# A change to a kernel

A Trainium2 kernel in Tile. Each change is traced through the code before it is run; then its result is given, and at the end why.

## The inputs

From the reference program:

~~~python
D_MODEL = 1024
BATCH = 1
SEQ = 512
DEPTH = 1
A_HEADS = 8
A_HEAD_DIM = 64
A_WIDTH = A_HEADS * A_HEAD_DIM
MOBA_BLOCK = 256
MOBA_TOPK = 3
MOBA_QCHUNK = 32
ROPE_THETA = 10000.0
B_HEADS = 4
B_HEAD_DIM = 128
B_WIDTH = B_HEADS * B_HEAD_DIM
MLSTM_CHUNK = 64
CONV_WIDTH = 4
D_FF = ((8 * D_MODEL + 3 * 256 - 1) // (3 * 256)) * 256
NORM_EPS = 1e-6
IN_SIZES = [A_WIDTH, A_WIDTH, A_WIDTH,
            2 * B_WIDTH,
            B_WIDTH, B_WIDTH,
            B_HEADS, B_HEADS,
            D_MODEL, D_MODEL]
IN_WIDTH = sum(IN_SIZES)
IN_SPLITS = [int(s) for s in np.cumsum(IN_SIZES)[:-1]]
CHUNK = 64
QBLK = 128
A_QBLK = CHUNK
HEAD_DIM = 64
A_DIM = A_HEADS * HEAD_DIM
IDX_HEADS = 8
IDX_DIM = 64
TOPK_MAX = 256
B_HEADS_2 = 8
B_DIM = B_HEADS_2 * HEAD_DIM
C_HEADS = 4
C_HEAD_DIM = 128
C_DIM = C_HEADS * C_HEAD_DIM
N_MEM = 256
N_BRANCH = 3
D_FF_2 = ((8 * D_MODEL // 3 + 255) // 256) * 256
REL_BUCKETS = 32
REL_MAX_DIST = 128
EPS = 1e-6
N_IN = sum(SPLIT_SIZES)
def setup_inputs(seed=0):
    out = dict(first_inputs(seed))
    for name, value in second_inputs(seed + 1).items():
        if name != "x":
            out[name + "_2"] = value
    return out
def setup_inputs(seed=0):
    import zlib
    import numpy as np
    out = dict(_drawn_inputs(seed))
    spreads = {}
    factors = {'b_igate': 64.0,
     'mlstm_norm_g': 3.429,
     'b_gate_2': 8.0,
     'g_mem_2': 8.0,
     'g_mix_post_2': 3.449,
     'g_ffn_pre_2': 3.342,
     'g_ffn_post_2': 16.196,
     'rel_bias_2': 4.226}
    for name, (base, spread) in spreads.items():
        noise = np.random.default_rng([zlib.crc32(name.encode()), seed]).standard_normal(out[name].shape)
        drawn = base * np.exp(spread * noise) if base else spread * noise
        out[name] = __import__('jax').numpy.asarray(drawn.astype(out[name].dtype))
    for name, factor in factors.items():
        out[name] = (out[name] * factor).astype(out[name].dtype)
    return out
~~~

## The kernel

This version passes the check below. Parts that the changes do not touch are left out, as marked.

~~~python
import math
from contextlib import ExitStack
import numpy as np
import concourse.bass as bass
import concourse.tile as tile
from concourse import mybir
F32 = mybir.dt.float32
F32R = mybir.dt.float32r
BF16 = mybir.dt.bfloat16
AF = mybir.ActivationFunctionType
ALU = mybir.AluOpType
AX = mybir.AxisListType
PSUM = bass.MemoryType.PSUM
DRAM = bass.MemoryType.DRAM
P = 128
S = 512
D = 1024
KD = D // P
NT = S // P
# ... lines 20 to 24 left out
NEG = -1.0e30
SENT = -3.0e38
INADM = -2.0e38
VEC_ORDER = (("norm_mix_g", 8), ("norm_ffn_g", 8), ("norm_final_g", 8), ("mlstm_norm_g", 4),
             ("conv_w", 32), ("g_mix_pre_2", 8), ("b_gate_2", 24), ("g_mem_2", 8),
             ("g_mix_post_2", 8), ("g_ffn_pre_2", 8), ("g_ffn_post_2", 8))
VOFF, _o = {}, 0
for _n, _w in VEC_ORDER:
    VOFF[_n] = _o
    _o += _w
NVEC = _o
def weight_plan():
    plan = []
    def fm(name, mat, cols, r0=0, kt=8):
        n = len(cols) // P
        L = kt * P
        step = 2 if kt == 4 else 1
        for i in range(0, n, step):
            blocks = [(r0, kt, cols[j * P:(j + 1) * P]) for j in range(i, min(i + step, n))]
            plan.append((name, mat, L, blocks))
    def tm(name, mat, cols):
        w = len(cols) // 2
        for c in range(2):
            cc = cols[c * w:(c + 1) * w]
            for r0 in (0, 512):
                plan.append((name, mat, 4 * w, [(r0, 4, cc)]))
    def rg(a, n):
        return list(range(a, a + n))
    def seven(name, mat, gate, up):
        plan.append((name, mat, 4 * P, [(0, 4, up), (512, 4, up), (0, 4, gate), (512, 4, gate)]))
    def ffn(name, up, down):
        f0 = 0
        for np_ in FF_PARTS:
            cols = []
            for j in range(f0, f0 + np_):
                gate, lin = rg(j * P, P), rg(DFF + j * P, P)
                if name in SEVEN and j >= SEVEN[name]:
                    seven(name + "_7", up, gate, lin)
                else:
                    fm(name + "_up", up, gate + lin)
            fm(name + "_dn", down, rg(0, D), r0=f0 * P, kt=np_)
            f0 += np_
    w = "w_in"
    tm("va", w, rg(1024, 512))
    for c in range(4):
        fm("ka", w, rg(512 + P * c, P))
        fm("qa", w, rg(P * c, P))
    fm("qkb", w, rg(1536, 1024))
    tm("vb", w, rg(2560, 256) + rg(3584, 4) + rg(2816, 256) + rg(3588, 4))
    fm("ob", w, rg(3072, 512))
    for g in range(2):
        fm("ga", w, rg(3592 + 512 * g, 512))
        fm("pa", "w_proj_a", rg(512 * g, 512), kt=4)
    for g in range(2):
        fm("gb", w, rg(4616 + 512 * g, 512))
        fm("pb", "w_proj_b", rg(512 * g, 512), kt=4)
    fm("wo", "w_out", rg(0, D))
    ffn("f1", "w_gate_up", "w_down")
    m = "w_mem_kv_2"
    fm("mk", m, rg(0, 512))
    tm("mv", m, rg(512, 512))
    w = "w_in_2"
    fm("iq", w, rg(1536, 512) + rg(2048, 64) + rg(2048, 64))
    tm("av", w, rg(1024, 512) + rg(2112, 8))
    fm("cq", w, rg(3656, 512))
    fm("bk", w, rg(2632, 512))
    fm("bq", w, rg(2120, 512))
    tm("bv", w, rg(3144, 512))
    for g in range(2):
        fm("gc", w, rg(4168 + 2048 + 512 * g, 512))
        fm("uc", "w_up_c_2", rg(512 * g, 512), kt=4)
    for c in range(4):
        fm("ak", w, rg(512 + P * c, P))
        fm("aq", w, rg(P * c, P))
    for g in range(2):
        fm("gb2", w, rg(4168 + 1024 + 512 * g, 512))
        fm("ub", "w_up_b_2", rg(512 * g, 512), kt=4)
    for g in range(2):
        fm("ga2", w, rg(4168 + 512 * g, 512))
        fm("ua", "w_up_a_2", rg(512 * g, 512), kt=4)
# ... lines 105 to 111 stand in the diff
DSA_C = 0
CUT = 2
NSPLIT = 6
NPT = 5
JOIN_AT = (2, 3) + (3, 3, 3, 4, 4, 4, 5, 5)
FIN_AT = (1, 1, 2, 2, 3, 3, 4, 4, 5, 5)
TOKEN_MAJOR = ("va", "vb", "mv", "av", "bv")
LNEXP = "natural_log_exp_and_others"
EXPTANH = "exp_and_others"
SILU = "silu_and_others"
class Build:
    def __init__(self, tc, ctx, ins, out):
        self.tc, self.nc, self.ins, self.out = tc, tc.nc, ins, out
        self.table = None
        self.sb = ctx.enter_context(tc.tile_pool(name="sb", bufs=1))
        self.ps = ctx.enter_context(tc.tile_pool(name="ps", bufs=1, space=PSUM))
        self.dr = ctx.enter_context(tc.tile_pool(name="dr", bufs=1, space=DRAM))
        self.cnt = 0
        self.hooks = []
        self.hold = 0.0
        self.later = []
        self.evq = []
        self.active = []
        self.strict = None
        self.deep = False
    def load_table(self, name, *after):
        with ExitStack() as order:
            for i in after:
                order.enter_context(self.tc.issue_after(i))
            self.table = self.nc.scalar.preload_act_table_set(name).ins
    def load_lnexp(self, *after):
        self.load_table(LNEXP, *after)
    def act(self, out, in_, func, **kw):
        if func in (AF.Exp, AF.Ln, AF.Tanh):
            with self.tc.issue_after(self.table):
                r = self.nc.scalar.activation(out, in_, func, **kw)
            self.last_exp = r.ins
            return r
        return self.nc.scalar.activation(out, in_, func, **kw)
    def act_group(self, calls, func):
        with self.tc.issue_after(self.last_exp):
            for out, in_, kw in calls:
                r = self.nc.scalar.activation(out, in_, func, **kw)
        self.load_lnexp(r.ins)
        self.hold = 1.1
    def t(self, tag, shape, dt=F32, bufs=1):
        self.cnt += 1
        return self.sb.tile(shape, dt, tag=tag, name=f"{tag}_{self.cnt}", bufs=bufs)
    def bank(self, tag, bufs):
        self.cnt += 1
        return self.ps.tile([P, 512], F32, tag=tag, name=f"p{tag}_{self.cnt}", bufs=bufs)
# ... lines 163 to 171 stand in the diff
        return self.t("tmp", shape or [P, S], dt, bufs=4)
    def sm(self, w):
        return self.t("small", [P, w], F32, bufs=24)
    def start(self, gen, rate=1):
        self.active.append([gen, rate, 0.0])
    def pe(self, r):
        if self.strict is not None:
            if self.strict != "start":
                self.tc.add_manual_dep(r.ins, self.strict.name, mybir.DependencyInfo(
                    mybir.DependencyClass.NoSync, mybir.DependencyReason.DATA), reason="issue order")
            self.strict = r.ins
        return r
    def mm(self, *args, **kw):
        return self.pe(self.nc.tensor.matmul(*args, **kw))
    def pump(self, amount=1.0):
        if self.hold > 0.0:
            self.hold -= amount
            return
        for a in list(self.active):
            a[2] += a[1] * amount
            while a[2] >= 1.0:
                a[2] -= 1.0
                try:
                    next(a[0])
                except StopIteration:
                    self.active.remove(a)
                    break
    def finish(self, gen):
        for a in list(self.active):
            if a[0] is gen:
                for _ in gen:
                    pass
                self.active.remove(a)
    def init_weights(self):
        self.halves = []
        off = 0
        self.chunks = []
        tail = []
        for ci, (name, mat, L, blocks) in enumerate(weight_plan()):
            H = len(blocks)
            seven = name.endswith("_7")
            self.chunks.append((off, H, L, seven))
            if seven:
                piece = lambda ps: [(name, ci, q, L, 4, P) for q in ps]
                self.halves += piece(HEAD) + tail + piece(MID)
                tail = piece(TAIL)
            else:
                self.halves += tail + [(name, ci, j, L, kt, len(cols)) for j, (r0, kt, cols) in enumerate(blocks)]
                tail = []
            off += P * H * L
        self.raw = {}
        self.split = {}
        at = lambda name: [i for i, h in enumerate(self.halves) if h[0] == name]
        self.place = {}
        for ids in (at("wo2")[KD - NWO:], at("f2_up")[:NUP], at("f2_dn")[-NDN:]):
            self.place.update(zip(ids, ("Yh", "Yl", "Y", "G")))
        self.wi = 0
        self.next_dma = 0
        self.next_sum = 0
        self.next_split = 0
    def emit_dma(self):
        ci = self.next_dma
        if ci >= len(self.chunks):
            return
        off, H, L, seven = self.chunks[ci]
        src = self.ins["wts"][off:off + P * H * L].rearrange("(p f) -> p f", p=P)
        if seven:
            self.seven_raw(ci, src, L)
            return
        r = self.t("raw", [P, H * L], F32, bufs=2)
        for w in self.pieces(ci, H * L):
            self.nc.sync.dma_start(r[:, w], src[:, w])
        self.raw[ci] = r
        self.next_dma += 1
    def seven_sums(self, ci):
        nc = self.nc
        off, H, L, seven = self.chunks[ci]
        src = self.ins["wts"][off:off + P * H * L].rearrange("(p f) -> p f", p=P)
        s1, s3, a22 = [self.t(tag, [P, L], F32, bufs=n) for tag, n in (("PT", NPT), ("PT", NPT), ("P", 5))]
        nc.sync.dma_start(s3, src[:, 2 * L:3 * L])
        nc.sync.dma_start(s1, src[:, L:2 * L])
        nc.gpsimd.dma_start(s3, src[:, 0:L], accum_op=ALU.add)
        nc.gpsimd.dma_start(s1, src[:, 0:L], accum_op=ALU.add)
        nc.sync.dma_start(a22, src[:, L:2 * L])
        self.raw[ci] = {"1": s1, "3": s3, "22": a22}
    def seven_raw(self, ci, src, L):
        r = self.t("raw", [P, 2 * L], F32, bufs=2)
        self.nc.sync.dma_start(r, src[:, 2 * L:4 * L])
        self.raw[ci].update({"11": r[:, 0:L], "12": r[:, L:2 * L]})
        self.next_dma += 1
    def seven_piece(self, ci, piece):
        raw = self.raw[ci]
        if piece not in raw:
            s = raw[piece] = self.t("T", [P, 4 * P], F32, bufs=2)
            a, b = ("1", "11") if piece == "2" else ("2", "12")
            self.nc.vector.tensor_add(s, raw[a], raw[b])
        return raw[piece]
    @staticmethod
    def pieces(ci, n):
        m = n // (4 if ci < 1 else 2 if ci < 2 else 1)
        return [slice(a, a + m) for a in range(0, n, m)]
    def emit_split(self):
        i = self.next_split
        if i >= len(self.halves):
            return
        name, ci, j, L, kt, w = self.halves[i]
        while self.next_dma <= min(ci + 1, len(self.chunks) - 1):
            while self.next_sum <= min(self.next_dma + 1, len(self.chunks) - 1):
                if self.chunks[self.next_sum][3]:
                    self.seven_sums(self.next_sum)
                self.next_sum += 1
            self.emit_dma()
        parts = []
        seven = self.chunks[ci][3]
        n = kt if seven else (kt + CUT - 1) // CUT
        place = self.place.get(i)
        if place in ("Yh", "Yl"):
            kept = self.t(place, [P, 2, L], F32R)
        for k0 in range(0, kt, n):
            m = min(n, kt - k0) * w
            if place is None:
                hi = self.t("whi", [P, m], F32R, bufs=NSPLIT)
                lo = self.t("wlo", [P, m], F32R, bufs=NSPLIT)
            elif place in ("Yh", "Yl"):
                hi, lo = kept[:, 0, k0 * w:k0 * w + m], kept[:, 1, k0 * w:k0 * w + m]
            else:
                hi, lo = self.t(place, [P, m], F32R, bufs=4), self.t(place, [P, m], F32R, bufs=4)
            r = self.seven_piece(ci, j) if seven else self.raw[ci][:, j * L + k0 * w:j * L + k0 * w + m]
            self.nc.scalar.copy(hi, r)
            self.nc.vector.tensor_sub(lo, r, hi.bitcast(F32))
            parts += [(hi[:, a:a + w], lo[:, a:a + w]) for a in range(0, m, w)]
        self.split[i] = parts
        self.next_split += 1
    def next_half(self, expect, ahead=None):
        i = self.wi
        name, ci, j, L, kt, w = self.halves[i]
        assert name == expect, (name, expect)
        if ahead is None and self.deep:
            cost = lambda k: 0 if k in self.place else 1 if self.halves[k][0].endswith("_7") else CUT
            n, ahead = cost(i), 0
            while i + ahead + 1 < len(self.halves) and n + cost(i + ahead + 1) <= NSPLIT and \
# ... lines 313 to 318 stand in the diff
            self.emit_split()
        self.wi += 1
        return self.split.pop(i)
    def done_tile(self, evac):
        self.evq.append(evac)
        if self.hooks:
            self.hooks.pop(0)()
        if not self.hooks:
            while self.evq:
                self.evq.pop(0)()
        for e in self.later:
            e[0] -= 1
        while self.later and self.later[0][0] <= 0:
            self.later.pop(0)[1]()
    def fm_tile(self, ws, rhs_hi, rhs_lo, cols):
        N = cols.stop - cols.start
        ps = self.bk_d()[:, 0:N]
        mm = self.mm
        for k, (hi, lo) in enumerate(ws):
            xh, xl = rhs_hi(k)[:, cols], rhs_lo(k)[:, cols]
            mm(ps, hi, xh, start=(k == 0), stop=False)
            mm(ps, hi, xl, start=False, stop=False)
            mm(ps, lo, xh, start=False, stop=(k == len(ws) - 1))
            self.pump(N / 4096.0)
        return ps
    def fm(self, name, rhs_hi, rhs_lo, evac, N=S):
        ps = self.fm_tile(self.next_half(name), rhs_hi, rhs_lo, slice(0, N))
        self.done_tile(lambda: evac(ps))
    def seven_prep(self, u, th, tl, src, g):
        nc = self.nc
        lo, hi = slice(0, 256), slice(256, 512)
        x = {}
        for i, (d, w) in enumerate(((0, lo), (4, lo), (4, hi))):
            x[("11", "21", "22")[i]] = [lambda k, p=p, d=d, w=w: u[p][:, k + d, w] for p in range(2)]
        for i in range(4):
            x["t%d" % (i + 1)] = [lambda k, p=p, i=i: p(k)[i * len(p(k)) // 4][:, i % (4 // len(p(k))), :]
                                  for p in (th, tl)]
        def step(k):
            a, b = self.tmp(), self.tmp()
            self.act(a, src(k), AF.Copy, scale=g(k))
            self.act(b, src(k + 4), AF.Copy, scale=g(k + 4))
            t = self.t("M4", [P, 4, 256])
            nc.vector.tensor_sub(t[:, 0, :], a[:, lo], a[:, hi])
            nc.vector.scalar_tensor_tensor(t[:, 1, :], t[:, 0, :], -1.0, b[:, hi], op0=ALU.mult, op1=ALU.subtract)
            nc.vector.tensor_sub(t[:, 2, :], b[:, hi], a[:, hi])
            nc.vector.scalar_tensor_tensor(t[:, 3, :], t[:, 1, :], -1.0, b[:, lo], op0=ALU.mult, op1=ALU.subtract)
            nc.scalar.copy(th(k)[0], t)
            n = 4 // len(tl(k))
            for i, d in enumerate(tl(k)):
                w = slice(i * n, (i + 1) * n)
                nc.vector.tensor_sub(d, t[:, w, :], th(k)[0][:, w, :].bitcast(F32))
        self.seeded = self.bk_o()
        nc.tensor.matmul(self.seeded, self.zb, self.zb[:, None, :].to_broadcast([P, 4, P]), start=True, stop=True)
        return x, [lambda k=k: step(k) for k in range(4)]
    def seven(self, name, x, pairs, evac):
        nc = self.nc
        def product(ps, b, start=False):
            hi, lo = x[b]
            kw = dict(skip_group_check=True)
            for k, (wh, wl) in enumerate(self.next_half(name)):
                self.mm(ps, wh, hi(k), start=start and k == 0, stop=False, **kw)
                self.mm(ps, wh, lo(k), start=False, stop=False, **kw)
                self.mm(ps, wl, hi(k), start=False, stop=k == 3, **kw)
        def head(q):
            q["g0"], q["c0"] = self.bk_s()[:, 0:256], self.bk_d()[:, 0:256]
            q["g1"] = self.seeded[:, 256 * (q["j"] % 2):256 * (q["j"] % 2) + 256]
            q["u2"], q["u4"] = [self.t(tag, [P, 256]) for tag in (("sc2", "sc3")[q["j"] % 2], "sc1")]
            product(q["g0"], "11", True)
        def seed(q):
            nc.scalar.copy(q["g1"], q["g0"])
        def mid(q):
            product(q["c0"], "t3", True)
            product(q["g1"], "t2")
            nc.scalar.copy(q["u2"], q["g1"])
            product(q["g0"], "21")
            product(q["g1"], "t1")
            nc.scalar.copy(q["u4"], q["g1"])
            q["lin"] = self.tmp()
            nc.vector.tensor_add(q["lin"][:, 256:512], q["u4"], q["c0"])
        def tail(q, between):
            product(q["g1"], "22")
            between()
            gate = evac[0](q["g0"], q["g1"])
            product(q["c0"], "t4")
# ... lines 403 to 407 left out
        for j in pairs:
            q = dict(j=j)
            head(q)
            if last is None:
# ... lines 412 to 416 left out
        if last is not None:
            tail(last, lambda: None)
        self.strict = None
    def fm_halves(self, name, n, rhs_hi, rhs_lo, evac, between=None):
# ... lines 421 to 425 left out
        if between is not None:
# ... lines 427 to 432 left out
    def tmaj(self, name, xh, xl, ntok, evac, by_k=False):
        mm = self.nc.tensor.matmul
        for c in range(2):
            ws = [self.next_half(name) for _ in range(2)]
            w = ws[0][0][0].shape[1]
            n = ntok if by_k and c == 0 else 2
            for t0 in range(0, ntok, n):
                bk = self.bk_s if by_k and c and t0 == 0 else self.bk_d
                pss = [bk() if i < 3 else self.bk_o() for i in range(n)]
                for kh in range(2):
# ... lines 443 to 445 left out
                    for i, k in order:
                        hi, lo = ws[kh][k]
                        kk = kh * 4 + k
                        sl = slice((t0 + i) * P, (t0 + i + 1) * P)
                        mm(pss[i][:, :w], xh[:, kk, sl], hi, start=(kk == 0), stop=False)
                        mm(pss[i][:, :w], xh[:, kk, sl], lo, start=False, stop=False)
                        mm(pss[i][:, :w], xl[:, kk, sl], hi, start=False, stop=(kk == 7))
# ... lines 453 to 457 left out
    def split_to(self, hi, lo, src, g=None):
        nc = self.nc
        if g is None:
            nc.scalar.copy(hi, src)
            nc.vector.tensor_sub(lo, src, hi.bitcast(F32))
        else:
            self.act(hi, src, AF.Copy, scale=g)
            nc.vector.scalar_tensor_tensor(lo, src, g, hi.bitcast(F32), op0=ALU.mult,
# ... lines 466 to 469 left out
    def quad(self, tag, dt=F32R, shape=None):
        return [self.t(tag, shape or [P, S], dt, bufs=4) for _ in range(4)]
# ... lines 472 to 477 left out
    def twin_heads(self, hi, lo, c, src):
        nc = self.nc
        for h, a, b in ((2 * c, slice(0, 64), slice(64, 128)), (2 * c + 1, slice(64, 128), slice(0, 64))):
            d, e = hi(h), lo(h)
# ... lines 482 to 497 left out
    def sq_add(self, acc, src, first, g=1.0, eng=None, tag=None):
# ... lines 499 to 501 left out
        else:
            q = (self.tmp() if tag is None else self.t(tag, [P, S], F32, bufs=NPT))[:, :acc.shape[1]]
            self.act(q, src, AF.Square, scale=g)
            (eng or nc.vector).tensor_add(acc, acc, q)
    def rsqrt_small(self, out, ms, w):
# ... lines 507 to 512 left out
        self.act(y, a, AF.Exp, scale=-0.5)
# ... lines 514 to 516 left out
    def bcast_rows(self, ps, cols, n=NT):
        for j in range(n):
            self.pe(self.nc.tensor.transpose(ps[:, j * P:(j + 1) * P], cols(j).to_broadcast([P, P]), self.ident))
    def stat_hooks(self, acc, tag, ntok=NT, copy=True, rows_to=None):
# ... lines 521 to 523 left out
        def cols():
            ps = self.bk_t() if copy else self.bk_s()
            for j in range(ntok):
                for i, a in enumerate(accs):
# ... lines 528 to 534 left out
        def rows():
            ps = self.bk_t() if copy else self.bk_s()
# ... lines 537 to 541 left out
            R = self.t("R", [P, S], F32, bufs=2) if rows_to is None else rows_to
# ... lines 543 to 545 left out
    def prologue(self):
# ... lines 547 to 554 left out
        wps = self.bk_t()
        for _ in range(NWARM):
# ... lines 557 to 596 left out
    def bias_table(self):
# ... lines 598 to 602 left out
        for a, n in ((0, 512), (512, 128)):
            oh = self.t("PT", [32, 512], F32, bufs=NPT)
            nc.sync.dma_start(oh[:, 0:n], ins["onehot"][:, a:a + n])
            ps = self.bk_s()
            nc.tensor.matmul(ps[0:8, :n], rb, oh[:, 0:n], start=True, stop=True)
            tb = self.t("PT", [8, 512], F32, bufs=NPT)
# ... lines 609 to 619 left out
    def gated(self, gname, uname, bias, u, R, y, merged, first, before_up=None, last=None, tanh=False):
# ... lines 621 to 623 left out
        def ev_gate(ps, j):
# ... lines 625 to 628 left out
            elif j % 4 == 3:
                self.act_group([(G[i], G[i], {} if bias is None else {"bias": self.vec("b_gate_2", bias(i))})
                                for i in range(j - 3, j + 1)], AF.Sigmoid)
        def ev_up(ps, j):
# ... lines 633 to 637 left out
            elif bias is not None:
# ... lines 639 to 643 left out
            if last is not None:
                last(j)
        for g in range(2):
            for j in range(4 * g, 4 * g + 4):
                self.fm(gname, self.acc_k(uh), self.acc_k(ul), lambda ps, j=j: ev_gate(ps, j))
            if g == 0 and before_up is not None:
                yy = before_up()
                if yy is not None:
# ... lines 652 to 661 left out
    def transpose_p(self, Pt, qt):
        nc = self.nc
        n = qt + 1
        ps = self.bk_t()
        for kt in range(n):
            nc.tensor.transpose(ps[:, kt * P:(kt + 1) * P], Pt[:, kt * P:(kt + 1) * P], self.ident)
        PT = self.t("PT", [P, S], F32, bufs=NPT)
        nc.scalar.copy(PT[:, :n * P], ps[:, :n * P])
        return PT
    def pv_pair(self, o, v, c, qt, PTs):
        nc = self.nc
        for kt in range(qt + 1):
            for hh in range(2):
                h = 2 * c + hh
                nc.tensor.matmul(o[64 * hh:64 * hh + 64, qt * P:(qt + 1) * P],
                                 v[:, kt, h * 64:(h + 1) * 64], PTs[hh][:, kt * P:(kt + 1) * P],
                                 start=(kt == 0), stop=(kt == qt))
    def pipeline(self, units, stages, ready=None):
        n = len(units)
        for step in range(n + len(stages) - 1):
            while ready is not None and step < n and units[step]["c"] not in ready:
                yield
            for i in range(len(stages)):
                u = step - i
                if 0 <= u < n:
                    stages[i](units[u])
            yield
    def moba(self, q, khi, klo, va, y, ready):
        nc = self.nc
        for _ in range(4):
            yield
        yield
        yield
        sc = 0.125
        o = {}
        units = [dict(c=c, qt=qt, hh=hh) for c in range(4) for qt in range(4) for hh in range(2)]
        pts = {}
        def s0(u):
            c, qt, h = u["c"], u["qt"], 2 * u["c"] + u["hh"]
            N = P * (qt + 1)
            s = u["s"] = self.bk_s()
# ... lines 703 to 724 left out
        def s1(u):
# ... lines 726 to 730 left out
            if qt < 2:
                self.act(Pt[:, :N], s[:, :N], AF.Exp, bias=u["nb"], scale=sc, accum_out=sm[:, 0:1])
            else:
                self.act(Pt[:, :256], s[:, :256], AF.Exp, bias=u["nb0"], scale=sc, accum_out=sm[:, 0:1])
                self.act(Pt[:, 256:N], s[:, 256:N], AF.Exp, bias=u["nb"], scale=sc, accum_out=sm[:, 1:2])
        def s2(u):
# ... lines 737 to 744 left out
        def s3(u):
            pts[u["hh"]] = u["PT"] = self.transpose_p(u["P"], u["qt"])
        def s4(u):
            c, qt = u["c"], u["qt"]
            if u["hh"] == 0:
                u["peer"] = None
                return
            if qt == 0:
                o[c] = self.bk_o()
            prev = units[units.index(u) - 1]
            self.pv_pair(o[c], va, c, qt, [prev["PT"], u["PT"]])
            if qt == 3:
                self.split_to(y[0][:, c, :], y[1][:, c, :], o[c])
        yield from self.pipeline(units, [s0, s1, s2, lambda u: None, s3, s4], ready)
    def mlstm(self, qb, kb, vb, gif, num, st):
# ... lines 760 to 766 left out
        self.act(w, w, AF.Exp, scale=-1.0)
        self.act(w, w, AF.Ln, bias=self.ones[:, 0:1])
        nc.vector.scalar_tensor_tensor(lf, fp, 0.0, w, op0=ALU.min, op1=ALU.subtract)
        for _ in range(4):
            yield
        ps = self.bk_s()
# ... lines 773 to 783 left out
        yield
        yield
# ... lines 786 to 789 left out
        def rows(h):
# ... lines 791 to 793 left out
            else:
                ql, kl = [self.t("T", [P, S], F32R, bufs=2) for _ in range(2)]
# ... lines 796 to 798 left out
            crow = self.bk_t()
# ... lines 800 to 806 left out
        units = [dict(h=h, j=j) for h in range(4) for j in range(NT)]
        def s0(u):
# ... lines 809 to 813 left out
            self.act(W[:, :N], Ms[h][:, j * P:], AF.Exp, bias=cc[:, j, h:h + 1], scale=-1.0)
# ... lines 815 to 817 left out
            s = self.bk_s()
            self.mm3(s[:, :W], [x[:, j * P:(j + 1) * P] for x in ks[h]], [x[:, S - W:] for x in qs[h]])
            s = u["s"] = s[:, W - N:W]
        def s1(u):
            N = S - P * u["j"]
            sc = u["sc"] = self.t("PT", [P, S], F32, bufs=NPT)
            nc.vector.scalar_tensor_tensor(sc[:, :N], u["s"][:, :N], dsc, u["W"][:, :N], op0=ALU.mult, op1=ALU.mult)
        def s2(u):
# ... lines 826 to 828 left out
            us = [x for x in units if x["h"] == h]
            o, o3 = self.bk_o(), self.bk_t()
# ... lines 831 to 841 left out
        def s3(u):
            h = u["h"]
            if u["j"] == 3:
                q = self.tmp()
                for t in range(NT):
                    self.act(q[:, t * P:(t + 1) * P], num[h][:, t, :], AF.Square, accum_out=msq[:, t, h:h + 1])
        rows(0)
        yield
        yield
        yield from self.pipeline(units, [s0, s1, s2, s3])
    def mlstm_out(self, num, ob, st, y):
# ... lines 853 to 857 left out
        self.act(fl, fl, AF.Exp, scale=-1.0)
# ... lines 859 to 875 left out
        yield
        for h in range(4):
            ps = self.bk_t()
# ... lines 879 to 887 left out
            yield
    def index_scores(self, iq, ikh, ikl, iw, score):
        nc = self.nc
        units = [dict(qt=qt, h=h) for qt in (1, 2, 3) for h in range(8)]
        def s0(u):
            qt, h = u["qt"], u["h"]
            N = P * (qt + 1)
            s = u["s"] = self.bk_s()
            self.qk(s[:, :N], iq(h)[:, qt * P:(qt + 1) * P], ikh[:, :N], ikl[:, :N])
        def s1(u):
            N = P * (u["qt"] + 1)
            r = u["r"] = self.t("P", [P, S], F32, bufs=5)
            self.act(r[:, :N], u["s"][:, :N], AF.Relu, scale=0.125)
        def s2(u):
            qt, h = u["qt"], u["h"]
            N = P * (qt + 1)
            sc = score[qt]
            w = iw[:, qt, h:h + 1]
            if h == 0:
                nc.vector.tensor_scalar(sc, u["r"][:, :N], w, None, op0=ALU.mult)
            else:
                nc.vector.scalar_tensor_tensor(sc, u["r"][:, :N], w, sc, op0=ALU.mult, op1=ALU.add)
            if h == 7:
                nc.vector.memset(sc[0:64, N - 64:N], INADM)
        yield from self.pipeline(units, [s0, s1, s2])
    def topk(self, score):
        nc = self.nc
        for qt in (1, 2, 3):
            sc = score[qt]
            for r in range(16):
                m8 = self.t("m8", [P, 8], F32, bufs=2)
                nc.vector.max(m8, sc)
                nc.vector.match_replace(sc, m8, sc, SENT)
                yield
            nc.vector.tensor_scalar(sc, sc, SENT, 1.0, op0=ALU.is_equal, op1=ALU.subtract)
            nc.vector.tensor_scalar(sc, sc, -NEG, None, op0=ALU.mult)
            yield
    def dsa(self, aq, akh, akl, av, mask, y, ready):
        nc = self.nc
        units = [dict(c=c, qt=qt, hh=hh) for c in range(4) for qt in range(4) for hh in range(2)]
        T, o = {}, {}
        def load_T(h):
            T[h] = self.t("T", [P, S], F32, bufs=2)
            src = bass.AP(tensor=self.tabd.tensor, offset=self.tabd.offset + h * P * 640 + 127,
                          ap=[[639, P], [1, S]])
            nc.sync.dma_start(T[h], src)
        def s0(u):
            c, qt, h = u["c"], u["qt"], 2 * u["c"] + u["hh"]
            N = P * (qt + 1)
            if qt == 0:
                load_T(h)
            s = self.bk_s()
            W = max(N, 256)
            self.qk(s[:, :W], aq(h)[:, qt * P:(qt + 1) * P], akh(h)[:, :W], akl(h)[:, :W])
            L = u["P"] = self.t("P", [P, S], F32, bufs=5)
            nc.vector.scalar_tensor_tensor(L[:, :N], s[:, :N], 0.125, T[h][:, 384 - P * qt:512],
                                           op0=ALU.mult, op1=ALU.add)
            m = self.sm(1)
            nc.vector.tensor_tensor_reduce(L[:, :N], L[:, :N], mask[qt][:, :N], 1.0, SENT,
                                           ALU.add, ALU.max, m)
            nb = u["nb"] = self.sm(1)
            nc.vector.tensor_scalar(nb, m, -1.0, None, op0=ALU.mult)
        def s1(u):
            N = P * (u["qt"] + 1)
            sm = u["sum"] = self.sm(1)
            self.act(u["P"][:, :N], u["P"][:, :N], AF.Exp, bias=u["nb"], accum_out=sm)
        def s2(u):
            self.softmax_finish(u["P"], u["sum"], P * (u["qt"] + 1))
        def s3(u):
            u["PT"] = self.transpose_p(u["P"], u["qt"])
        def s4(u):
            c, qt = u["c"], u["qt"]
            if u["hh"] == 0:
                return
            if qt == 0:
                o[c] = self.bk_o()
            prev = units[units.index(u) - 1]
            self.pv_pair(o[c], av, c, qt, [prev["PT"], u["PT"]])
            if qt == 3:
                y.append(self.t("Y", [P, S], F32, bufs=4))
                nc.scalar.copy(y[c], o[c])
        yield from self.pipeline(units, [s0, s1, s2, s3, s4], ready)
    def stick(self, bk, bqh, bql, bv, y):
        nc = self.nc
        units = [dict(c=c, kt=kt, hh=hh) for c in range(4) for kt in (3, 2, 1, 0) for hh in range(2)]
        A, Ah, Al, o, dual = {}, {}, {}, {}, {}
        def values(c):
            d = dual[c] = self.t("D8", [P, NT, 4, 64], F32R)
            v = bv[:, :, c * P:(c + 1) * P].rearrange("p t (i x) -> p t i x", i=2)
            nc.scalar.copy(d[:, :, 0::3, :], v)
            nc.vector.tensor_sub(d[:, :, 1:3, :], v, d[:, :, 0::3, :].bitcast(F32))
        values(0)
        low = self.t("M4", [P, 2, 384], F32R)
        def s0(u):
            c, kt, h = u["c"], u["kt"], 2 * u["c"] + u["hh"]
            N = S - P * kt
            W = max(N, 256)
            z = self.bk_s()
            self.qk(z[:, :W], bk(h)[:, kt * P:(kt + 1) * P], bqh(h)[:, S - W:], bql(h)[:, S - W:])
            z = u["z"] = z[:, W - N:]
            nc.tensor.matmul(z[:, :P], self.identb, self.strictb, start=False, stop=True, skip_group_check=True)
            sp = u["sp"] = self.tmp()
            a = sp[:, :N]
            self.act(a, z[:, :N], AF.Abs)
            self.act(a, a, AF.Exp, scale=-1.0)
            self.act(a, a, AF.Ln, bias=self.ones[:, 0:1])
            nc.vector.scalar_tensor_tensor(a, z[:, :N], 0.0, a, op0=ALU.max, op1=ALU.add)
            if kt < 3:
                hi = u["hi"] = self.t("P", [P, S], F32R, bufs=5)
                lo = u["lo"] = self.t("P", [P, S], F32R, bufs=5)
                self.split_to(hi[:, :N], lo[:, :N], a)
        def s1(u):
            c, kt, h = u["c"], u["kt"], 2 * u["c"] + u["hh"]
            N = S - P * kt
            z, sp = u["z"], u["sp"]
            if kt == 3:
                nc.tensor.matmul(z[:, :N], self.ntri, sp[:, :N], start=False, stop=True, skip_group_check=True)
            else:
                for part in (u["hi"], u["lo"]):
                    nc.tensor.matmul(z[:, :N], self.ntrir, part[:, :N], start=False, stop=True,
                                     skip_group_check=True)
                n = N - P
                parts = [Ah[h][:, 0:n], Al[h][:, 0:n]] if kt < 2 else [A[h][:, 3 * P:]]
                for part in parts:
                    nc.tensor.matmul(z[:, P:N], self.nones if kt < 2 else self.nones.bitcast(F32), part,
                                     start=False, stop=True, skip_group_check=True)
            if kt == 3:
                A[h] = self.t("A", [P, S], F32, bufs=2)
            if kt > 0:
                nc.gpsimd.tensor_copy(A[h][:, kt * P:(kt + 1) * P], sp[:, :P])
                if kt < 3:
                    r = A[h][:, (kt + 1) * P:]
                    nc.gpsimd.tensor_add(r, r, sp[:, P:N])
                    Ah[h] = self.t("T", [P, S], F32R, bufs=2)
                    Al[h] = low[:, u["hh"], :]
# ... lines 1023 to 1041 stand in the diff
                y.append(self.t("Y", [P, S], F32, bufs=4))
            m, r = (slice(64, 128), slice(0, 64)) if hh else (slice(0, 64), slice(64, 128))
            q = self.tmp()
            nc.scalar.copy(q[m, :], o[hh][r, :])
# ... lines 1046 to 1052 stand in the diff
        units = [dict(h=h, g=g) for h in range(4) for g in range(2)]
        o = {}
        def s0(u):
            h, g = u["h"], u["g"]
            s = u["s"] = self.bk_s()
            for i in range(2):
                q0 = (2 * g + i) * P
                self.mm3(s[:, 256 * i:256 * (i + 1)], [cq[:, p, h, q0:q0 + P] for p in range(2)],
                         [mk[:, p, h, :] for p in range(2)])
            m = self.sm(2)
            nc.vector.reduce_max(m, s.rearrange("p (a b) -> p a b", a=2), axis=AX.X)
            nb = u["nb"] = self.sm(2)
            nc.vector.tensor_scalar(nb, m, -sc, None, op0=ALU.mult)
        def s1(u):
            Pt = u["P"] = self.t("P", [P, S], F32, bufs=5)
            sm = u["sum"] = self.sm(2)
            for i in range(2):
                self.act(Pt[:, 256 * i:256 * (i + 1)], u["s"][:, 256 * i:256 * (i + 1)], AF.Exp,
                                     bias=u["nb"][:, i:i + 1], scale=sc, accum_out=sm[:, i:i + 1])
        def s2(u):
            r = self.sm(2)
            nc.vector.reciprocal(r, u["sum"])
            Pt = u["P"]
            for i in range(2):
                w = Pt[:, 256 * i:256 * (i + 1)]
                nc.vector.tensor_scalar(w, w, r[:, i:i + 1], None, op0=ALU.mult)
        def s2b(u):
            Pt = u["P"]
            ps = self.bk_t()
            for kt in range(2):
                for i in range(2):
                    nc.tensor.transpose(ps[:, (2 * kt + i) * P:(2 * kt + i + 1) * P],
                                        Pt[:, 256 * i + kt * P:256 * i + (kt + 1) * P], self.ident)
            u["PT"] = [self.t("PT", [P, S], F32R, bufs=NPT) for _ in range(2)]
            self.split_to(*u["PT"], ps)
        def s3(u):
            h, g = u["h"], u["g"]
            if g == 0:
                o[h] = self.bk_o()
            for kt in range(2):
                vs = [mv[0][:, kt, h * P:(h + 1) * P], mv[1][kt][:, h * P:(h + 1) * P]]
                self.mm3(o[h][:, 256 * g:256 * (g + 1)], vs, [x[:, 256 * kt:256 * (kt + 1)] for x in u["PT"]],
                         kt == 0, kt == 1)
            if g == 1:
                self.split_to(y[0][:, h, :], y[1][:, h, :], o[h])
        yield from self.pipeline(units, [s0, s1, s2, s2b, s3])
    def ffn(self, name, u, st, down_evac, part_hook=None, halves=None, x7=None, halves_done=None):
        nc = self.nc
        uh, ul = u
        rh, rl = self.acc_k(uh), self.acc_k(ul)
        f0 = 0
        for p, n in enumerate(FF_PARTS):
            ah, al = self.pair_tiles("Ba", "Bb"), self.pair_tiles("Ca", "Cb")
            sil = {}
            full = slice(0, S)
            def ev_g(ps, j, w=full):
                a = self.tmp()[:, w]
                nc.vector.tensor_mul(a, ps, st["R"][:, w])
                self.last_silu = self.act(a, a, AF.Silu).ins
                sil[j, w.start] = a
            def ev_u(ps, j, w=full):
                b = self.tmp()[:, w]
                nc.vector.tensor_mul(b, ps, st["R"][:, w])
                a = sil.pop((j, w.start))
                nc.vector.tensor_mul(a, a, b)
                self.split_to(ah(j)[:, w], al(j)[:, w], a)
            j0 = 0
            if halves is not None and p == 0:
                j0 = NUP // 2
                self.fm_halves(name + "_up", NUP, rh, rl, lambda ps, i, w: (ev_u if i % 2 else ev_g)(ps, i // 2, w),
                               halves)
                self.strict = None
                x7 = halves_done()
            def ev_7g(g0, g1):
                a = self.tmp()
                nc.vector.tensor_mul(a[:, 0:256], g0, st["R"][:, 0:256])
                nc.vector.tensor_mul(a[:, 256:512], g1, st["R"][:, 256:512])
                self.last_silu = self.act(a, a, AF.Silu).ins
                return a
            def ev_7(j, a, lin):
# ... lines 1133 to 1135 left out
            j7 = n if name not in SEVEN else min(max(SEVEN[name] - f0, j0), n)
# ... lines 1137 to 1141 left out
            if part_hook is not None:
                part_hook(p)
            k0 = KD - NDN if halves is not None and p == 2 else KD
# ... lines 1145 to 1148 left out
    def block1(self):
# ... lines 1150 to 1178 left out
        klo = self.pair_tiles("Bb", "G")
# ... lines 1180 to 1284 left out
        self.ffn("f1", u, st, ev_dn, part_hook, x7=x7)
# ... lines 1286 to 1301 left out
    def block2(self, nx):
# ... lines 1303 to 1310 left out
        def both_cols():
            ps = self.bk_t()
            for i, a in enumerate((nx["a1"], nx["a2"])):
# ... lines 1314 to 1330 left out
        def rows(key):
            ps = self.bk_t()
# ... lines 1333 to 1344 left out
        def ev_mv(c, tk, ps, w):
            if not mvl:
                mvl.extend(self.t("A", [P, S], F32R, bufs=2) for _ in range(2))
# ... lines 1348 to 1368 left out
        ikh, ikl = [self.t("T", [P, S], F32R, bufs=2) for _ in range(2)]
# ... lines 1370 to 1474 left out
        def ev_post(ps, k, w=slice(0, S)):
# ... lines 1476 to 1478 left out
            else:
                self.sq_add(acc[:, w], ps, k == 0, tag="PT")
# ... lines 1481 to 1489 left out
        def join(k, w, r):
# ... lines 1491 to 1495 left out
            self.sq_add(accx[:, w], X(k)[:, w], k == 0, eng=nc.gpsimd, tag="PT")
# ... lines 1497 to 1532 left out
        def halves_done():
# ... lines 1534 to 1537 left out
            self.later += [[1 + k // 2, f] for k, f in enumerate(steps)]
            self.deep = True
            return x7
        self.ffn("f2", u, st, ev_dn, None, between, None, halves_done)
# ... lines 1542 to 1550 left out
def host_arrays(inp):
# ... lines 1552 to 1567 left out
    vecs = [g[n].reshape(-1, P).T for n, _ in VEC_ORDER]
# ... lines 1569 to 1592 left out
def kernel(**inputs):
    import concourse.bacc as bacc
    from concourse.bass_utils import run_bass_kernel_spmd
# ... lines 1596 to 1608 left out
~~~

## The check

Each version is built for the chip and then run in the instruction-level simulator with its race detector on. The run must end, and the outputs must be finite and agree with the reference within bounds. A version can fail by a data race, a semaphore race, a deadlock, NaN or inf, wrong values, a read of memory that it has not written, or a refusal by the build. The simulator fills memory that was never written with NaN and refuses most reads of bytes that still belong to an earlier tile. Tile gives a tile its slot at its first write; tiles of one tag take their slots in the order in which the code first writes them, while other ready work may be reordered; a deadlock over slots is found when the kernel is built.

## Change 1, to the kernel above

~~~diff
--- before.py
+++ after.py
@@ -105,7 +105,7 @@
     fm("wo2", "w_out_2", rg(0, D))
     ffn("f2", "w_ffn_in_2", "w_ffn_out_2")
     return plan
-SEVEN = {"f1": 2, "f2": 5}
+SEVEN = {"f1": 2, "f2": 6}
 HEAD, MID, TAIL = ("11",), ("3", "2", "12", "1"), ("4", "22")
 NWARM = 40
 MOBA_C = 0
@@ -163,9 +163,9 @@
     def bk_d(self):
         return self.bank("d", 3)
     def bk_s(self):
-        return self.bank("s", 3)
+        return self.bank("s", 4)
     def bk_t(self):
-        return self.bank("t", 1)
+        return self.bank("s", 4)
     def bk_o(self):
         return self.bank("o", 1)
     def tmp(self, shape=None, dt=F32):
@@ -313,6 +313,7 @@
                     i + ahead + 1 not in self.place:
                 ahead += 1
                 n += cost(i + ahead)
+            ahead = max(ahead, 1)
         elif ahead is None:
             ahead = 0 if expect in TOKEN_MAJOR else 1
         while self.next_split <= i + ahead and self.next_split < len(self.halves):
@@ -1023,19 +1024,28 @@
                     a = A[h][:, kt * P:]
                     nc.gpsimd.tensor_copy(Ah[h][:, 0:N], a)
                     nc.gpsimd.tensor_sub(Al[h][:, 0:N], a, Ah[h][:, 0:N].bitcast(F32))
-            a = self.t("PT", [P, S], F32, bufs=NPT)[:, :N]
-            hi, lo = [self.t("PT", [P, S], F32R, bufs=NPT)[:, :N] for _ in range(2)]
+            a = sp[:, :N]
+            hi, lo = u["a"] = [self.t("PT", [P, S], F32R, bufs=NPT)[:, :N] for _ in range(2)]
+            self.act(hi, z[:, :N], AF.Exp)
             self.act(a, z[:, :N], AF.Exp)
-            nc.vector.tensor_copy(hi, a)
             nc.vector.tensor_sub(lo, a, hi.bitcast(F32))
-            u["a"] = hi, lo
+        def product(u, i):
+            c, kt, hh = u["c"], u["kt"], u["hh"]
+            if kt == 3 and i == 0:
+                o[hh] = self.bk_s() if hh else self.bk_o()
+            nc.tensor.matmul(o[hh][:, kt * P:], dual[c][:, kt, 2 * hh:2 * hh + 2, :], u["a"][i],
+                             start=kt == 3 and i == 0, stop=True, skip_group_check=True)
         def s2(u):
+            i = units.index(u)
+            if i > 0:
+                second(units[i - 1])
+            product(u, 0)
+        def s3(u):
+            if u is units[-1]:
+                second(u)
+        def second(u):
             c, kt, hh = u["c"], u["kt"], u["hh"]
-            if kt == 3:
-                o[hh] = self.bk_t() if hh else self.bk_o()
-            w = dual[c][:, kt, 2 * hh:2 * hh + 2, :]
-            for i, part in enumerate(u["a"]):
-                nc.tensor.matmul(o[hh][:, kt * P:], w, part, start=kt == 3 and i == 0, stop=True, skip_group_check=True)
+            product(u, 1)
             if kt > 0:
                 return
             if hh == 0:
@@ -1046,7 +1056,7 @@
             nc.vector.tensor_add(y[c][m, :], o[hh][m, :], q[m, :])
             if hh == 1 and c < 3:
                 values(c + 1)
-        yield from self.pipeline(units, [s0, s1, s2])
+        yield from self.pipeline(units, [s0, s1, s2, s3])
     def memattn(self, cq, mk, mv, y):
         nc = self.nc
         sc = float(P) ** -0.5
~~~

### Trace

1. The diff, hunk by hunk.
- `SEVEN["f2"]` goes from 5 to 6: pair j=5 of f2 moves from `seven` to `fm`; touches chunks and tags "raw", "PT", "P", "T".
- `bk_s` and `bk_t` both return `bank("s", 4)`: tag "t" disappears.
- `ahead = max(ahead, 1)` in deep mode: touches "whi"/"wlo" and placed halves.
- `stick.s1`: `a` reuses `sp`; `hi` is written by an Exp activation; two "PT" tiles per unit instead of three.
- `product`, `s2`, `s3`, `second`: the lo matmul is delayed by one unit; `o[1]` comes from `bk_s()`.
- The pipeline gains `s3`.

2. PSUM space. d 3 + s 4 + o 1 = 8 tiles of [128, 512] fp32, 2 KiB per partition each. The Trainium skill, "PSUM — Partial Sum Buffer", gives 8 banks, so it fits as 3+3+1+1 did.

3. Order in `stick`. `pipeline` runs `stages[i](units[step - i])` with i rising, so step n issues s0(n), s1(n-1), s2(n-2), s3(n-3). `s2(i)` issues `second(i-1)`, then `product(i, 0)`. Unit index is 8c + 2(3-kt) + hh.
- z(n) is first written in step n and last read by the two Exps in step n+1.
- `o[1]` for c=0: `product(1, 0)` in step 3. Its last write and reads are in `second(7)`, step 10. It holds one "s" slot for steps 3 to 10.

4. Question: does the long-lived `o[1]` deadlock the four "s" slots? First writes in order: z0, z1, z2, z3, o1, z4, ...
- Step 3: z3 is written while z2 is live; z0 and z1 have all readers issued. o1 needs a slot; z2's readers were issued just before. At most z3 and o1 depend on later code.
- Step 6: o1, z5, z6 are the tiles with later readers: 3 of 4.
- Step 10: z10 written with z9 and o1 live, then `second(7)` finishes o1. Step 11: z11, then new `o[1]` in `product(9, 0)`.
The slot comes at first write from the free slots of the tag, so the z tiles rotate through the other three. In the passing code "o" has one slot and "s" had three for the same z chain, and the chain still has three. Other streams pumped alongside (`gated` uses `bk_d`) are partly left out. Under a strict rotation z7 would wait for o1, whose last matmul needs exp(z7); the pool is described as allocating from free slots, which rules that out.

5. Bank "o", one slot. `o[0]` for c=0: first write step 2 (`product(0,0)`), last use `second(6)` in s2(7), step 9. The next `o[0]` is `product(8,0)`, step 10. Release precedes it. The dictionary: `second(7)` reads `o[1]` in step 10, before the reassignment in step 11; `second(6)` reads `o[0]` in step 9, before step 10. Both names hold the right tile.

6. Accumulation. For unit 1: `start=True` on `o[1][:, 384:]` clears the bits of the whole bank, by the PSUM page's zero-region rule; the weight is 2×64 = 128 columns, so all four quadrants. `second(1)` adds lo on columns 384:512. Unit 3 (kt=2) writes 256:512: overwrite on 256:384, add on 384:512. kt=0 covers 0:512. `o[0]` and `o[1]` are separate banks, so interleaving them clears nothing foreign. Each unit gets hi once and lo once: units 0 to 30 by `second(units[i - 1])`, unit 31 by `s3` in step 34 of `range(32 + 4 - 1)`.

7. `dual`. `values(c + 1)` runs in `second(7)`, step 10, directly before `product(8, 0)` reads `dual[1]`. "D8" has one slot; the last reader of `dual[0]` is `product(7, 1)`, issued at the top of the same `second`. The name exists before its first read and the old tile is releasable. `y.append` occurs in `second(6)`, before `second(7)` uses `y[c]`.

8. "PT", NPT = 5. s1(n) in step n+1 writes hi(n), lo(n). hi(n) is read in step n+2; lo(n) in step n+3. At step n+1, before s2(n-1): lo(n-2), hi(n-1), lo(n-1) still have later readers; hi(n), lo(n) make exactly 5. For n=2: lo0, hi1, lo1, hi2, lo2; hi0 was freed by `product(0,0)` in step 2. It fits with no spare. The earlier code needed hi(n-1), lo(n-1), a, hi, lo, also 5, so the peak is unchanged. A "PT" tile of another stream held across a yield would be the sixth; `transpose_p` holds such tiles in `dsa`, and whether that overlaps `stick` is in lines left out.

9. Reuse of `sp`. `self.act(a, z[:, :N], AF.Exp)` overwrites `sp` after the `ntri` matmul and the GpSimd `tensor_copy`/`tensor_add` that read it, all on one tile, so Tile adds write-after-read waits. No later code reads the softplus values: `A[h]` holds the copy. "tmp" has 4 slots: sp(n), sp(n-1) and `q` make 3; sp ends in s1 as before.

10. Operands. ScalarE writing an F32R tile: `self.act(hi, src, AF.Copy, scale=g)` and `nc.scalar.copy(hi, src)` write that dtype, the first through the same activation instruction; the Trainium skill does not say more about Exp to float32r. Both Exps read z from PSUM on ScalarE, one engine, into SBUF. `lo = a - hi` holds whatever rounding hi took, as both evaluate the same input. `tensor_sub` has two SBUF inputs from partition 0.

11. Merged tag elsewhere. `dsa`: the score bank is consumed in s0 and the transpose bank in s3, so at most two are live. `memattn`: s(n), s(n-1), plus the transpose bank, 3 of 4. `mlstm.s2`: `o3 = self.bk_t()` beside two score banks, 3. Any moment that fitted 3+1 separate slots fits 4 shared ones, but the merged tag now fixes one first-write order across former "s" and "t" tiles; code order satisfies it.

12. `ahead = max(ahead, 1)`. The loop stops at zero only when the next half is placed, absent, or over budget. Budget: cost at most CUT = 2 each, 4 ≤ NSPLIT = 6, so one ahead fits. Past the end, `self.next_split < len(self.halves)` guards. A placed next half: after `self.deep = True` these are the first four of the last NDN "f2_dn" halves, tags "Yh", "Yl", "Y", "G", of which only the first is now split one half earlier. Question: do those tags still hold tiles read after that point? A split waits on ScalarE/VectorE for the slot while the current half's matmuls use already split tiles. The last readers of those tags in the f2 phase are in lines left out. `ffn` itself keeps its activations in "Ba", "Bb", "Ca", "Cb".

13. `SEVEN`. `weight_plan` tests `j >= SEVEN[name]` and `ffn` computes `j7` from `SEVEN[name] - f0`, so producer and consumer shift together, and `assert name == expect` stays consistent. 22 pairs: 16 by `seven` instead of 17. `q["g1"]` uses `j % 2` halves of `seeded`; starting at 6 uses half 0. `seeded` is written over all 512 columns with `start=True`, so the bits are set on both halves. `seven_sums` starts its "PT" and "P" tiles one chunk later, lowering the pressure beside `tag="PT"` squares.

14. Weighing. No printed line gives a race, an unwritten read or a wrong sum. The tightest places are "PT" at exactly 5 of 5 and the earlier split into placed tags; either would show as a slot deadlock at build, and neither follows from the printed code. The riskiest new access is the overwrite of `sp` by the second Exp, closed by its position after the GpSimd reads of the same tile in `s1`. The forecast is a pass, with deadlock as the leading alternative.

Verdict before the run: it passes the check (chance of passing: 70 in 100).

### Result

The version passed the check.

## Why change 1 passed

A near version deadlocked:

~~~text
DeadlockException: Deadlock detected!
Tile ps2_283_1247 (needed by I-1248, InstMatmult from kernel.py::490) is waiting for a slot of tag 's2' of pool 'ps' (bufs=1); all of that tag's slots are held by ps2_253_1149.
Tile ps0_332_1390 (needed by I-1391, InstMatmult from kernel.py::490) is waiting for a slot of tag 's0' of pool 'ps' (bufs=1); all of that tag's slots are held by ps0_296_1287.
Tile Bb_602_2471 (needed by I-2497, InstTensorTensor from kernel.py::1233) is waiting for a slot of tag 'Bb' of pool 'sb' (bufs=1); all of that tag's slots are held by Bb_80_489.
[cut]
~~~

From that version to this one (the hunks that bear on the fault; 5 others are left out):

~~~diff
--- before.py
+++ after.py
@@ -135,5 +135,4 @@
         self.strict = None
         self.deep = False
-        self.turn, self.n_s = 0, 4
     def load_table(self, name, *after):
         with ExitStack() as order:
@@ -165,8 +164,7 @@
         return self.bank("d", 3)
     def bk_s(self):
-        self.turn = (self.turn + 1) % self.n_s
-        return self.bank("s%d" % self.turn, 1)
+        return self.bank("s", 4)
     def bk_t(self):
-        return self.bk_s()
+        return self.bank("s", 4)
     def bk_o(self):
         return self.bank("o", 1)
~~~

The weakest place was the four PSUM banks outside "d" and "o". `bk_s` and `bk_t` both return `self.bank("s", 4)`, and a new tile may take any free slot of that tag. Unless holders are themselves stuck behind another wait, a tile blocks for good only when all four holders still have uses written later in the code. In `stick`, `o[1]` holds one slot from step 3 to step 10; with z(n-1) and z(n) that makes 3 of 4.

The near version fixed the bank in Python: `self.turn = (self.turn + 1) % self.n_s`, then `self.bank("s%d" % self.turn, 1)`. With `self.n_s` at 4, the fourth call after a tile returns to that tile's one-slot tag, even when other banks are free. Its message fits this, though it does not say whether another bank was free: `ps2_283_1247` waits for tag 's2' (bufs=1), held by `ps2_253_1149`, and `ps0_332_1390` waits likewise on 's0'.

The message does not say which code made the holders. The low tile numbers point to the first block, not `stick`. The holder is likely a bank kept across a `yield` while other code's `bk_s` calls advanced `self.turn`. The 'Bb' wait is likely a consequence, with `klo` unreleased.

The rule comes from the code and the message: a tile waits until its own tag frees a slot. The Trainium skill, "PSUM — Partial Sum Buffer", supplies only the 8 banks, which 3 + 4 + 1 fills. Behaviour on the chip: not run.

The trace in hindsight. Step 4 decided it: free-slot allocation leaves three slots beside `o[1]`, and it named strict rotation as the deadlock case, the mechanism the near version shows.

Step 13 is false in "starts its "PT" and "P" tiles one chunk later". Pair 5 through `fm` has 256 columns at kt=8, step 1, so two chunks replace one `seven` chunk. The first `seven` chunk moves at least two later.

Steps 4, 8, 11 and 12 rested on left-out lines: concurrent streams, other "PT" holders, the lifetime of `o3`, and readers of the placed tags. The pass settles that "PT" at 5 of 5 and the earlier placed split do not deadlock in this build.

To carry over. When PSUM tags are merged or banks are handed out in turn, check whether a new tile may take any free slot or one fixed slot. For a shared tag, count the tiles with later-written readers at each first write; for a fixed turn, check that each holder's last reader is written before the turn comes back, counting calls from interleaved streams.
